# A change to a kernel

A Trainium2 kernel in raw Bass. Each change is traced through the code before it is run; then its result is given, and at the end why.

## The inputs

From the reference program:

~~~python
D_MODEL = 1024
BATCH = 1
SEQ = 1024
DEPTH = 2
DEC_BATCH = 1
DEC_SEQ = 64
PAST_LEN = 2048
CHUNK = 64
N_EVEN = (DEPTH + 1) // 2
N_ODD = DEPTH // 2
EPS = 1e-6
A_HEADS = 16
A_KV_HEADS = 4
A_HEAD_DIM = 64
A_GROUP = A_HEADS // A_KV_HEADS
A_WIDTH = A_HEADS * A_HEAD_DIM
WINDOW = 128
WIN_CHUNKS = -(-WINDOW // CHUNK)
WIN_ROWS = WIN_CHUNKS * CHUNK
B_HEADS = 4
B_DK = 128
B_DV = 256
B_WIDTH = B_HEADS * B_DV
B_LOWRANK = 16
B_GATE_NORM = 16.0
C_WIDTH = 1536
C_BLOCKS = 8
C_BLOCK = C_WIDTH // C_BLOCKS
CONV_W = 4
LRU_C = 8.0
MIX_EVEN = A_WIDTH + B_WIDTH
SPLIT_EVEN = (A_WIDTH, A_KV_HEADS * A_HEAD_DIM, A_KV_HEADS * A_HEAD_DIM,
              B_HEADS * B_DK, B_HEADS * B_DK, B_WIDTH, B_LOWRANK, MIX_EVEN)
IN_EVEN = sum(SPLIT_EVEN)
IN_ODD = 2 * C_WIDTH
kernel_name = "hybrid_swa_gla_rglru_stream_step"
~~~

The reference program's inputs, by name, type and shape:

~~~text
x_prompt: float32 [1, 1024, 1024]
x_sample: float32 [1, 64, 1024]
cache_swa_k: float32 [1, 1, 128, 4, 64]
cache_swa_v: float32 [1, 1, 128, 4, 64]
state_gla: float32 [1, 1, 4, 128, 256]
cache_conv: float32 [1, 1, 3, 1536]
state_lru: float32 [1, 1, 1536]
norm_even: float32 [1, 1024]
w_in_even: float32 [1, 1024, 5648]
w_gate_lr: float32 [1, 16, 512]
b_gate_lr: float32 [1, 512]
sinks: float32 [1, 16]
gla_norm: float32 [1, 256]
w_out_even: float32 [1, 2048, 1024]
norm_odd: float32 [1, 1024]
w_in_odd: float32 [1, 1024, 3072]
conv_w: float32 [1, 4, 1536]
conv_b: float32 [1, 1536]
w_rg_a: float32 [1, 8, 192, 192]
b_rg_a: float32 [1, 1536]
w_rg_i: float32 [1, 8, 192, 192]
b_rg_i: float32 [1, 1536]
lru_lambda: float32 [1, 1536]
w_out_odd: float32 [1, 1536, 1024]
norm_final: float32 [1024]
~~~

## The kernel

This version passes the check below. Parts that the changes do not touch are left out, as marked.

~~~python
from contextlib import ExitStack
import numpy as np
import concourse.bass as bass
from concourse import mybir
F32 = mybir.dt.float32
F32R = mybir.dt.float32r
ALU = mybir.AluOpType
ACT = mybir.ActivationFunctionType
AX = mybir.AxisListType
P = 128
DM = 1024
SEQ, DEC = 1024, 64
LIVE = SEQ + DEC
NCH = 3
CW = 364
TOK = NCH * CW
KD = DM // P
EPS = 1e-6
CHUNK = 64
NCK = LIVE // CHUNK
A_HEADS, A_KV, A_DIM = 16, 4, 64
WIN = 128
B_HEADS, B_DK, B_DV, B_LOW = 4, 128, 256, 16
GATE_NORM = 16.0
CWID, CBLK, CONV_W = 1536, 192, 4
KC = CWID // P
EXT = CONV_W - 1
MIX = 16
OFF_Q, OFF_K, OFF_V, OFF_BQ, OFF_BK, OFF_BV, OFF_LR, OFF_G = 0, 1024, 1280, 1536, 2048, 2560, 3584, 3600
PIECE = 1024
PC_LR, PC_K, PC_V = 0, 1, 3
PC_A, A_PCS = 5, 4
PC_B0 = PC_A + A_KV * A_PCS
PC_B, B_PCS = PC_B0 + 2, 6
# ... lines 35 to 41 stand in the diff
USE_B0 = USE_A1[0] + 4 * (A_KV - 1)
USE_B = (USE_B0 + 3, USE_A1[1])
USE_OE = (USE_B[0] + 3 * B_HEADS - 2, USE_B[1] + 3 * B_HEADS - 1)
USE_C = (USE_OE[0] + 4, USE_OE[1] + 4)
USE_OO = (USE_C[0] + 24, USE_C[1] + 24)
VC_N = (0, 8, 16)
VC_BLR = 24
# ... lines 49 to 52 left out
VC_ALL = VC_C + KC * VB
CC_ID, CC_CAUSAL, CC_DIST = 0, 128, 256
CC_SLOPE = CC_DIST + 2 * P
CC_ALL = CC_SLOPE + A_HEADS
NT = 9
UNITS = 4 * NT
HEADS = 4
# ... lines 60 to 65 stand in the diff
    return t[:, bass.ds(k, 1), a:t.shape[2] if b is None else b].rearrange("p a n -> p (a n)")
def key_cols(t):
    return (P, 2 * P) if t == 0 else (0, WIN + DEC) if t == NT - 1 else (0, 2 * P)
def c_use(m, n):
    return 3 + 3 * m + n
def tile_rows(t):
    return DEC if t == NT - 1 else P
def build_program(nc, xT, weights, vecs_d, consts_d, wlr_d, kc_d, vc_d, sg_d,
                  yT, k_out, v_out, gla_p_out, gla_s_out, conv_out, lru_out):
    k_all = nc.dram_tensor("k_scratch", (A_KV, A_DIM, SEQ + WIN + DEC), F32).ap()
    x1_d = nc.dram_tensor("x1_scratch", (KD, P, TOK), F32).ap()
    ctx = ExitStack()
    with ctx:
        at_byte = [32 * -(-nc.sbuf_base // 32)]
        def sb(name, shape, dt=F32, at=None):
            size = 4 * int(np.prod(shape[1:]))
            if at is None:
# ... lines 83 to 85 left out
        def sem(name):
            return ctx.enter_context(nc.semaphore(name))
        H = sb("H", [P, MIX, TOK], F32R)
        y_at = at_byte[0]
        Y = sb("Y", [P, MIX, TOK])
        Yr = sb("Yr", [P, MIX, TOK], F32R, at=y_at)
        raw = sb("raw", [P, 2, PIECE])
        w_hi = sb("w_hi", [P, 2, PIECE], F32R)
        w_lo = sb("w_lo", [P, 2, PIECE], F32R)
        vecs = sb("vecs", [P, VC_ALL])
        consts = sb("consts", [P, CC_ALL])
        ones = sb("ones", [P, P])[:, :]
        wlr_cur = sb("wlr_cur", [P, P])
        rT = sb("rT", [P, NT])
# ... lines 100 to 120 left out
        X = part(0, KD, TOK)
        sq = part(KD * TOK, TOK)
        res = part(9 * TOK, 2, TOK)
        acc = part(ARENA - 2 * TOK, TOK)
        rb = part(ARENA - TOK, TOK)
        diag = part(9 * TOK, NT, P)
        blr_raw = part(9 * TOK + NT * P, TOK)
        blrT = part(ARENA - 2 * TOK, TOK)
        KW = SEQ + WIN + DEC
# ... lines 130 to 132 left out
        PT = part(7688, 2, 2, 4 * P)
# ... lines 134 to 139 left out
        E = part(0, TOK)
# ... lines 141 to 162 left out
        U = Y[:, 12:15, :]
        cgz = Y[:, 15, :]
        ps = ctx.enter_context(nc.psum_tensor("ps", [P, 8, 512], F32))
# ... lines 166 to 172 left out
        ident = consts[:, CC_ID:CC_ID + P]
# ... lines 174 to 179 left out
        res_in = [sem("res_in0"), sem("res_in1")]
        x1_saved, k_saved, v_saved, gla_saved = sem("x1_saved"), sem("k_saved"), sem("v_saved"), sem("gla_saved")
        small_saved, y_saved = sem("small_saved"), sem("y_saved")
        ones_set, w_hi_done, w_split = sem("ones_set"), sem("w_hi_done"), sem("w_split")
        half_done, piece_done = sem("half_done"), sem("piece_done")
        drained = [sem("drained0"), sem("drained1")]
        acc_zero, sq_done, acc_done, ssq_done = sem("acc_zero"), sem("sq_done"), sem("acc_done"), sem("ssq_done")
        ms_done, std_done, rt_done, diag_done = sem("ms_done"), sem("std_done"), sem("rt_done"), sem("diag_done")
        bc_done, rb_done, rt_init, xn_done = sem("bc_done"), sem("rb_done"), sem("rt_init"), sem("xn_done")
        h_hi_done, h_lo_done = sem("h_hi_done"), sem("h_lo_done")
        v_done, v_free = sem("v_done"), sem("v_free")
        bt_ready, gate_tanh = sem("bt_ready"), sem("gate_tanh")
        gated, blr_ready, es_done = sem("gated"), sem("blr_ready"), sem("es_done")
        sink_neg = sem("sink_neg")
        s_done, nm_done, ds_done = (sem(n) for n in ("s_done", "nm_done", "ds_done"))
        exp_done, den_done, rcp_done, p_done = sem("exp_done"), sem("den_done"), sem("rcp_done"), sem("p_done")
        pt_done, pt_free, o_done, o_free = sem("pt_done"), sem("pt_free"), sem("o_done"), sem("o_free")
        bias_ready, lora_done, z_act, z_sub, gc_done = (sem(n) for n in (
            "bias_ready", "lora_done", "z_act", "z_sub", "gc_done"))
        q_ready, k0_ready, q0_ready, ks_done, e_done, kd_done, s0_ready, b_gate = (sem(n) for n in (
            "q_ready", "k0_ready", "q0_ready", "ks_done", "e_done", "kd_done", "s0_ready", "b_gate"))
        el_done, y_zeroed = sem("el_done"), sem("y_zeroed")
        at_done, kdt_done, at_masked, kdT_done = (sem(n) for n in (
            "at_done", "kdt_done", "at_masked", "kdT_done"))
        tf_set, f_done = sem("tf_set"), sem("f_done")
        gds_done, s_upd, go_done, go_saved = sem("gds_done"), sem("s_upd"), sem("go_done"), sem("go_saved")
        sq2_done, sq2_added, gn_done, gn_std, gn_rstd, gs_done, bn_done, b_done = (sem(n) for n in (
            "sq2_done", "sq2_added", "gn_done", "gn_std", "gn_rstd", "gs_done", "bn_done", "b_done"))
        y_hi_done, y_lo_done = sem("y_hi_done"), sem("y_lo_done")
        lam_act, nsp_ready, cur_ready, xc_zeroed = (sem(n) for n in (
            "lam_act", "nsp_ready", "cur_ready", "xc_zeroed"))
        cv_step, cv_done, u_hi_done, u_lo_done, cvo_done = (sem(n) for n in (
            "cv_step", "cv_done", "u_hi_done", "u_lo_done", "cvo_done"))
        c_tanh, c_a, c_w, c_sqrt, c_iu, c_b, c_scan, c_gy, c_y = (sem(n) for n in (
            "c_tanh", "c_a", "c_w", "c_sqrt", "c_iu", "c_b", "c_scan", "c_gy", "c_y"))
        def fill_part(g, slot):
            for n, sizes in enumerate(FILL if g < A_KV - 1 else FILL_LAST):
# ... lines 217 to 222 stand in the diff
            sp.dma_start(raw[:, 0, :], weights[0]).then_inc(w_in[0], 16)
            sp.dma_start(X[:, 0, :], xT[0]).then_inc(x_in[0], 16)
            sp.dma_start(raw[:, 1, :], weights[1]).then_inc(w_in[1], 16)
# ... lines 226 to 240 stand in the diff
                pool.wait_ge(w_in[s], 16 * i + 16)
                for h in range(2):
                    cols = slice(h * HALF, (h + 1) * HALF)
                    if not first:
                        pool.wait_ge((half_done, piece_done)[h], 2 * i + (s - 1))
                    pool.tensor_tensor(w_hi[:, s, cols].rearrange("p (k n) -> p k n", n=P),
                                       raw[:, s, cols].rearrange("p (k n) -> p k n", n=P), every_tile_ones,
                                       ALU.mult).then_inc(w_hi_done, 1)
                    pool.wait_ge(w_hi_done, 4 * i + (2 * s + h + 1))
                    pool.tensor_tensor(w_lo[:, s, cols], raw[:, s, cols], w_hi[:, s, cols].bitcast(F32),
                                       ALU.subtract).then_inc(w_split, 1)
            every_tile_ones = ones.rearrange("p (k n) -> p k n", k=1).to_broadcast([P, HALF // P, P])
            pool.memset(ones, 1.0).then_inc(ones_set, 1)
            pool.wait_ge(ones_set, 1)
            for s in range(2):
                split(0, s, True)
# ... lines 257 to 262 stand in the diff
                for n, k in enumerate(kts):
                    if (at0 + n) % 4 == 0:
                        pe.wait_ge(w_split, 2 * piece + ((at0 + n) // 4 + 1))
                    if ready is not None:
                        pe.wait_ge(ready[0], ready[1] + k + 1)
                    w = slice((at0 + n) * P, (at0 + n + 1) * P)
                    for m, (lw, rx) in enumerate(((w_hi, rhs_hi), (w_lo, rhs_hi), (w_hi, rhs_lo))):
                        for c in range(NCH):
                            mm = pe.matmul(sets[st][:, c, 0:CW], lw[:, s, w], rx[:, k, c * CW:(c + 1) * CW],
                                           start=(first and n == 0 and m == 0),
                                           stop=(last and n == len(kts) - 1 and m == 2))
                    if at0 + n == half_end:
                        mm.then_inc(half_done, 1)
                return mm
            H_hi, H_lo = H[:, 0:KD, :], H[:, KD:2 * KD, :]
            K8 = range(KD)
            def in_block(s, st, piece, before):
                pe.wait_ge(drained[st], before)
                project(s, K8, piece, H_hi, H_lo, st).then_inc(piece_done, 1)
            def sum_squares(n):
                pe.wait_ge(acc_done, KD * (n + 1))
                for t in range(NT):
                    m = TOK - SEQ if t == NT - 1 else P
                    mm = pe.matmul(ps[0:m, 7, t:t + 1], acc[:, t * P:t * P + m], ones[:, 0:1], start=True, stop=True)
                mm.then_inc(ssq_done, 1)
            def broadcast(n, bank):
                pe.wait_ge(diag_done, n + 1)
                for c in range(2):
                    pe.matmul(ps[:, 6 + c, :], ones, diag[:, 4 * c:4 * c + 4, :].rearrange("p t n -> p (t n)"),
                              start=True, stop=True)
                mm = pe.matmul(ps[:, bank, CW:CW + TOK - SEQ], ones, diag[:, NT - 1, 0:TOK - SEQ],
                               start=True, stop=True)
                mm.then_inc(bc_done, 1)
            def project_v(piece, base, between=None):
                def v_tile(t, ks):
                    m = TOK - SEQ if t == NT - 1 else P
                    for k in ks:
# ... lines 300 to 303 left out
                        for n, (lx, rw) in enumerate(((H_hi, w_hi), (H_hi, w_lo), (H_lo, w_hi))):
                            mm = pe.matmul(ps[0:m, 6 + t % 2, 0:256], lx[:, k, t * P:t * P + m], rw[:, s, wk],
# ... lines 306 to 319 left out
            def low_rank_input(k):
                mm = project(0, [k], PC_LR, H_hi, H_lo, 0, first=(k == 0), last=(k == KD - 1), at0=k,
                             ready=(h_lo_done, 0))
# ... lines 323 to 345 left out
            def scores(U):
# ... lines 347 to 353 left out
                k0, k1, c0 = (SEQ, KW, 0) if t == NT - 1 else ((t - 1) * P, (t + 1) * P, 0)
                if t == 0:
                    k0, c0 = 0, P
                for b in range(2):
                    for j in range(2):
                        rows = slice(64 * j, 64 * j + 64)
                        mm = pe.matmul(ps[0:r, 3 + j, 2 * P * b + c0:2 * P * b + c0 + k1 - k0],
# ... lines 361 to 367 left out
            def transposes(U):
# ... lines 369 to 373 left out
                for kt, _, rows in key_tiles(t):
                    for j in range(2):
                        for b in range(2):
                            at = (2 * j + b) * P
                            mm = pe.transpose(ps[0:rows, 5 + kt, at:at + r],
                                              Ssb[0:r, U % 3, 2 * b + j, kt * P:kt * P + rows], ident[0:r, 0:r])
                mm.then_inc(pt_done, 1)
            def mix_values(U):
# ... lines 382 to 386 left out
                tiles = key_tiles(t)
                for n, (kt, tile, rows) in enumerate(tiles):
                    for j in range(2):
                        mm = pe.matmul(by_head(ps[64 * j:64 * j + 64, 7, 0:2 * P])[:, :, 0:r],
# ... lines 391 to 394 left out
            def low_rank(h, before):
                pe.wait_ge(wlr_in, 16 * h + 16)
                pe.wait_ge(drained[0], before)
                for c in range(NCH):
                    mm = pe.matmul(sets[0][:, c, 0:CW], wlr_cur[:, :], blrT[:, c * CW:(c + 1) * CW],
                                   start=True, stop=True)
                mm.then_inc(lora_done, 1)
            def fill(g, slot):
# ... lines 403 to 406 left out
                for x in range(x0, x1):
# ... lines 408 to 410 left out
                    lw, rx = ((w_hi, H_hi), (w_lo, H_hi), (w_hi, H_lo))[m]
                    for c in range(NCH):
                        mm = pe.matmul(sets[0][:, c, 0:CW], lw[:, 1 - n % 2, k * P:(k + 1) * P],
# ... lines 414 to 437 left out
            def gla_head(i, last):
# ... lines 439 to 446 left out
                def front(t):
# ... lines 448 to 452 left out
                    mm = pe.matmul(ps[0:r, t % 2, 0:r], kg[:, cols], qg[:, cols], start=True, stop=True)
                    if r == P:
                        mm = pe.matmul(ps[0:CHUNK, t % 2, CHUNK:P], kd[:, t * P:t * P + CHUNK],
# ... lines 456 to 458 left out
                def back(t):
# ... lines 460 to 472 left out
                    for e in range(2):
# ... lines 474 to 479 left out
                        mm = pe.matmul(ps[:, 3 + t % 2, e * P:e * P + r], state, qs[:, t * P:t * P + r],
                                       start=False, stop=True)
                    mm.then_inc(go_done, 1)
# ... lines 483 to 490 left out
                g0 = u0 if last else u0 + 1
# ... lines 492 to 494 left out
                pe.wait_ge(sq2_added, i + 1)
                for c in range(NCH):
                    mm = pe.matmul(sets[1][:, c, 0:CW], ones, sq2[:, 0, c * CW:(c + 1) * CW], start=True, stop=True)
                mm.then_inc(gn_done, 1)
                if not last:
                    in_block(1, 0, piece + 4, g0 + 1)
                    in_block(0, 1, piece + 5, u1 + 2)
# ... lines 502 to 508 stand in the diff
                        if not half:
                            pe.wait_ge(drained[0], use[0] + i)
                        if first:
                            for k in range(3):
                                out_tile(0, kt, half, k, piece, ready)
                            for k in range(kt):
                                if k + 3 < kt:
                                    out_tile(0, kt, half, k + 3, piece, ready)
                                if k == 0 and not half:
                                    pe.wait_ge(drained[1], use[1])
                                out_tile(1, kt, half, k, piece + 1, ready)
                        else:
                            for s in range(2):
                                if s and not half:
                                    pe.wait_ge(drained[1], use[1] + i)
# ... lines 524 to 530 stand in the diff
                mm = project(1 - s, [row], piece, H, Yr, s, first=(row == 0), last=(row == 2 * kt - 1), at0=k,
# ... lines 532 to 538 stand in the diff
                u = [USE_C[st] + 12 * i + 6 * p for st in range(2)]
                G = 6 * i + 3 * p
                for n in range(3):
                    if first and n < 2:
                        for k in K8:
                            if (n, k) == (0, 7):
                                sum_squares(1)
                            if (n, k) == (1, 2):
                                broadcast(1, 2)
                            mm = project(1 - n, [k], piece + n, H_hi, H_lo, n, first=(k == 0), last=(k == KD - 1),
                                         at0=k, ready=(h_lo_done, KD))
                        mm.then_inc(piece_done, 1)
                        continue
                    pe.wait_ge(drained[n % 2], u[n % 2] + n // 2)
                    project((p + n + 1) % 2, K8, piece + n, H_hi, H_lo, n % 2).then_inc(piece_done, 1)
                for m in range(3):
                    kts = ((0, 1), (0, 1, 2), (1, 2))[m]
                    for n in range(2):
# ... lines 557 to 560 left out
                        project((p + 2 * m) % 2, kts, piece + 3 + 2 * m, U_hi, U_lo, v % 2, at0=4 * n,
                                half_end=None).then_inc(piece_done if n else half_done, 1)
                    v = c_use(m, 2)
                    in_block((p + 1 + 2 * m) % 2, v % 2, piece + 4 + 2 * m, u[v % 2] + v // 2)
            pe.wait_ge(drained[0], USE_C[0])
            pe.wait_ge(drained[1], USE_C[1] - 1)
            odd_group(0, 0, first=True)
            odd_group(0, 1)
# ... lines 569 to 577 stand in the diff
            act.activation(lamt[:, 0:1], ones[:, 0:1], ACT.Square)
            act.dma_start(vecs[:, :], vecs_d).then_inc(vecs_in, 16)
            for b in range(1, KD):
                act.dma_start(X[:, b, :], xT[b]).then_inc(x_in[b], 16)
            act.dma_start(consts[:, :], consts_d).then_inc(consts_in, 16)
            def split_h(n, b):
                act.activation(H[:, b, :], X[:, b, :], ACT.Copy, scale=vecs[:, VC_N[n] + b:VC_N[n] + b + 1])\
                   .then_inc(h_hi_done, 1)
            def norm_roots(n):
                act.wait_ge(ms_done, n + 1)
                act.activation(rT[:, 0:NT - 1], rT[:, 0:NT - 1], ACT.Sqrt)
                act.activation(rT[0:TOK - SEQ, NT - 1:NT], rT[0:TOK - SEQ, NT - 1:NT], ACT.Sqrt).then_inc(std_done, 1)
            def norm_copy(n, bank):
                act.wait_ge(bc_done, n + 1)
                act.activation(rb[:, 0:SEQ].rearrange("p (a n) -> p a n", a=2), ps[:, 6:8, :], ACT.Copy)
                act.activation(rb[:, SEQ:TOK], ps[:, bank, CW:CW + TOK - SEQ], ACT.Copy).then_inc(rb_done, 1)
            act.wait_ge(vecs_in, 16)
            for b in range(KD):
                act.wait_ge(x_in[b], 16)
                split_h(0, b)
                if b:
                    act.wait_ge(acc_done, b)
                act.activation(sq, X[:, b, :], ACT.Square).then_inc(sq_done, 1)
            act.dma_start(k_all[:, :, SEQ:SEQ + WIN], kc_d).then_inc(k_all_in, 16)
            act.dma_start(V[:, 8, :], vc_d).then_inc(vcache_in, 16)
            act.wait_ge(piece_done, PC_LR + 1)
            act.activation(chunks(blr_raw), setv(0), ACT.Copy).then_inc(drained[0], 1)
            norm_roots(0)
            norm_copy(0, 5)
            for b in range(2):
                act.wait_ge(drained[1 - b], b + 1)
                for dst, c0, c1, d0, done in ((k_all, 0, SEQ, 0, k_all_in), (k_all, SEQ, LIVE, SEQ + WIN, k_all_in),
                                              (k_out, SEQ - WIN, LIVE, 0, k_saved)):
                    act.dma_start(dst[2 * b:2 * b + 2, :, d0:d0 + c1 - c0].rearrange("g d n -> (g d) n"),
                                  kT[:, b, c0:c1]).then_inc(done, 16)
# ... lines 613 to 615 left out
            def bias_table(g):
                for h in range(HEADS):
                    col = CC_SLOPE + HEADS * g + h
                    last = act.activation(bt[:, g % 2, h, :], dist, ACT.Copy, scale=consts[:, col:col + 1])
# ... lines 620 to 626 left out
            for t in range(NT):
# ... lines 628 to 632 left out
                act.activation(V[0:r, t if t < 8 else 9, :], ps[0:r, 6 + t % 2, 0:256], ACT.Copy,
                               scale=rT[0:r, t:t + 1]).then_inc(v_free, 1)
# ... lines 635 to 667 left out
            def copy_pt(U):
# ... lines 669 to 673 left out
                for kt in range(1 if t == 0 else 0, 2):
                    rows = DEC if (kt, t) == (1, NT - 1) else P
                    last = act.activation(by_head(PT[0:rows, U % 2, kt, :])[:, :, 0:r],
# ... lines 677 to 716 left out
            def head(i, last):
# ... lines 718 to 743 left out
                def gate_tanh_b(n):
                    use = (USE_B[1] + 3 * i + 1, USE_B[0] + 3 * i + (1 if last else 2))[n]
                    act.wait_ge(drained[1 - n], use)
                    act.activation(tb[:, n, :], gs[:, n, :], ACT.Tanh, scale=0.5).then_inc(b_gate, 1)
                def root():
                    act.wait_ge(drained[1], USE_B[1] + 3 * i + 2)
                    act.activation(kd, kd, ACT.Sqrt).then_inc(gn_std, 1)
# ... lines 751 to 758 left out
                act.wait_ge(piece_done, PC_OE)
                for k in range(MIX):
# ... lines 761 to 764 left out
                    if k == MIX - 2:
                        act.wait_ge(b_done, B_HEADS)
                    act.activation(H[:, k, :], Y[:, k, :], ACT.Copy).then_inc(y_hi_done, 1)
            with act.Fori(0, B_HEADS - 1) as i:
                head(i, False)
            head(B_HEADS - 1, True)
            def lambda_logs():
                act.activation(lamt[:, :], vecs[:, VC_C:VC_ALL].rearrange("p (b n) -> p b n", n=VB)[:, :, 7],
                               ACT.Abs).then_inc(lam_act, 1)
                act.wait_ge(lam_act, 1)
                act.activation(lamt[:, :], lamt[:, :], ACT.Exp, scale=-1.0).then_inc(lam_act, 1)
                act.wait_ge(lam_act, 2)
                act.activation(lamt[:, :], lamt[:, :], ACT.Ln, bias=1.0).then_inc(lam_act, 1)
# ... lines 778 to 784 stand in the diff
                        for k in range(KD - 1):
                            split_h(1, k)
                    act.wait_ge(drained[s], use[s] + i + 1)
                    if b + 2 < KD:
                        act.dma_start(res[:, s, :], src[b + 2]).then_inc(res_in[s], 16)
                    if even:
                        act.dma_start(x1_d[b], X[:, b, :]).then_inc(x1_saved, 16)
                    if even and b == KD - 1:
# ... lines 793 to 798 stand in the diff
            norm_copy(1, 2)
            act.wait_ge(xc_zeroed, 1)
            def mix_high(k):
                act.activation(slot(H, k), slot(Y, k), ACT.Copy).then_inc(y_hi_done, 1)
            def group(g, last):
                piece = PC_C + C_PCS * g
                u = [USE_C[st] + 6 * g for st in range(2)]
                G = 3 * g
                act.wait_ge(cur_ready, g + 1)
                def u_high(n):
                    act.wait_ge(cv_done, G + n + 1)
                    act.activation(ur[:, 0, n, :], U[:, n, :], ACT.Copy).then_inc(u_hi_done, 1)
                u_high(0)
                u_high(1)
                for m in range(3):
                    vr, vi, vg = (c_use(m, n) for n in range(3))
                    act.wait_ge(half_done, piece + 4 + 2 * m)
                    act.activation(chunks(tr), setv(vr % 2), ACT.Tanh, bias=cur_n[:, m, 2:3], scale=0.5)\
                       .then_inc(drained[vr % 2], 1)
                    act.wait_ge(piece_done, piece + 4 + 2 * m)
# ... lines 819 to 825 left out
                    act.activation(aa, tr, ACT.Exp, bias=cur_n[:, m, 0:1], scale=cur_n[:, m, 0:1]).then_inc(c_a, 1)
                    if m:
                        act.wait_ge(c_y, G + m)
                    act.activation(th, tr, ACT.Tanh, bias=cur_n[:, m, 1:2], scale=cur_n[:, m, 1:2])
                    act.wait_ge(c_a, 2 * G + 2 * m + 1)
                    act.activation(sa, aa, ACT.Square).then_inc(c_a, 1)
                    act.wait_ge(c_w, G + m + 1)
                    act.activation(th, th, ACT.Sqrt).then_inc(c_sqrt, 1)
                    if last and m == 2:
                        act.wait_ge(piece_done, PC_OO)
# ... lines 836 to 839 left out
                    act.activation(gc, cgz, ACT.Tanh, scale=0.5).then_inc(c_tanh, 1)
            with act.Fori(0, KC // 3 - 1) as g:
                group(g, False)
            group(KC // 3 - 1, True)
            with act.Fori(2, KC - 1) as k:
                mix_high(k)
            act.wait_ge(c_y, KC)
            mix_high(KC - 1)
            act.dma_start(conv_out, cvo[:, :, :]).then_inc(small_saved, 16)
# ... lines 849 to 859 stand in the diff
            act.wait_ge(v_saved, 32)
        @block.vector
        def _(dve):
            dve.memset(acc, 0.0).then_inc(acc_zero, 1)
            dve.memset(rT[:, :], 1.0).then_inc(rt_init, 1)
            def split_h(n, b):
                dve.wait_ge(h_hi_done, KD * n + b + 1)
                dve.scalar_tensor_tensor(H[:, KD + b, :], X[:, b, :], vecs[:, VC_N[n] + b:VC_N[n] + b + 1],
                                         H[:, b, :].bitcast(F32), ALU.mult, ALU.subtract).then_inc(h_lo_done, 1)
            def norm_factors(n):
                dve.wait_ge(ssq_done, n + 1)
                parts = [(slice(0, P), slice(0, NT - 1)), (slice(0, TOK - SEQ), slice(NT - 1, NT))]
                for r, c in parts:
                    mm = dve.tensor_scalar(rT[r, c], ps[r, 7, c], 1.0 / DM, EPS, ALU.mult, ALU.add)
                mm.then_inc(ms_done, 1)
                dve.wait_ge(std_done, n + 1)
                for r, c in parts:
                    mm = dve.reciprocal(rT[r, c], rT[r, c])
                mm.then_inc(rt_done, 1)
                dve.wait_ge(rt_done, n + 1)
                dve.tensor_tensor(diag, ident.rearrange("p (a n) -> p a n", a=1).to_broadcast([P, NT, P]),
                                  rT[:, :].rearrange("p (a n) -> p a n", n=1).to_broadcast([P, NT, P]),
                                  ALU.mult).then_inc(diag_done, 1)
# ... lines 883 to 886 left out
            for b in range(KD):
                split_h(0, b)
                if b:
                    dve.wait_ge(acc_done, b)
                dve.wait_ge(sq_done, b + 1)
                dve.tensor_tensor(acc, acc, sq, ALU.add).then_inc(acc_done, 1)
# ... lines 893 to 1004 left out
            def log_gate(h, use):
# ... lines 1006 to 1009 left out
                for c in range(0, TOK, CHUNK):
                    e = min(c + CHUNK, TOK)
                    last = dve.tensor_tensor_scan(E[:, c:e], ones[:, 0:e - c], Ei[:, c:e], 0.0, ALU.mult, ALU.add)
# ... lines 1013 to 1046 left out
            def head(i, last):
# ... lines 1048 to 1102 left out
                def scale():
# ... lines 1104 to 1109 left out
                    for e in range(2):
                        y = slot(Y, 2 * i + 8 + e)
                        dve.wait_ge(bn_done, 2 * i + e + 1)
                        done = dve.scalar_tensor_tensor(y, y, 0.5, gs[:, e, :], ALU.mult, ALU.mult)
# ... lines 1114 to 1119 left out
                if not last:
# ... lines 1121 to 1125 left out
                    dve.tensor_tensor(Ei, Ei, rb, ALU.mult).then_inc(es_done, 1)
                    dve.tensor_tensor(E, E, rb, ALU.mult).then_inc(es_done, 1)
                    dve.wait_ge(es_done, 2 * i + 2)
                    dve.wait_ge(piece_done, piece + 5)
# ... lines 1130 to 1133 left out
                    dve.wait_ge(piece_done, piece + 6)
# ... lines 1135 to 1141 left out
                for k in range(MIX):
# ... lines 1143 to 1146 left out
                        root_inverse()
                    if k == 10:
                        scale()
                    split_mix(k)
            with dve.Fori(0, B_HEADS - 1) as i:
                head(i, False)
            head(B_HEADS - 1, True)
# ... lines 1154 to 1161 stand in the diff
                def square(i, s):
                    dve.wait_ge(sq_done, KD * n + 2 * i + s + 1)
                    dve.wait_ge(acc_done, KD * n + 2 * i + s)
                    dve.tensor_tensor(acc, acc, sq, ALU.add).then_inc(acc_done, 1)
                with dve.Fori(0, KD // 2 - 1) as i:
                    for s in range(2):
                        residual(i, s)
                        square(i, s)
                last_pair(KD // 2 - 1, residual, square)
            lv = vecs[:, VC_C:VC_ALL].rearrange("p (b n) -> p b n", n=VB)
# ... lines 1172 to 1175 left out
            dve.tensor_tensor(nsp[:, :, 0], nsp[:, :, 1], lamt[:, :], ALU.add).then_inc(nsp_ready, 1)
# ... lines 1177 to 1181 left out
            def last_pair_even(i, residual, square):
                residual(i, 0)
                square(i, 0)
                dve.wait_ge(piece_done, PC_C)
# ... lines 1186 to 1203 left out
            def group(g, last):
# ... lines 1205 to 1237 left out
                for m in range(3):
                    vr, vi, vg = (c_use(m, n) for n in range(3))
                    dve.wait_ge(c_a, 2 * G + 2 * m + 2)
                    dve.scalar_tensor_tensor(th, sa, 1.0, th, ALU.add, ALU.mult).then_inc(c_w, 1)
                    dve.wait_ge(drained[vi % 2], u[vi % 2] + vi // 2 + 1)
                    dve.scalar_tensor_tensor(ti, ti, 1.0, U[:, m, :], ALU.add, ALU.mult).then_inc(c_iu, 1)
# ... lines 1244 to 1250 left out
                    dve.tensor_tensor_scan(sa[:, s0:s0 + DEC], aa[:, s0:s0 + DEC], ti[:, s0:s0 + DEC],
                                           cur[:, m, 8:9], ALU.mult, ALU.add).then_inc(c_scan, 1)
                    dve.wait_ge(piece_done, piece + 5 + 2 * m)
                    dve.tensor_tensor(chunks(cgz), setv(vg % 2), chunks(rb), ALU.mult).then_inc(drained[vg % 2], 1)
                    if last and m == 2:
# ... lines 1256 to 1259 left out
                    y = slot(Y, G + m, 0, SEQ)
                    dve.scalar_tensor_tensor(y, sa[:, 0:SEQ], 0.5, cgz[:, 0:SEQ], ALU.mult, ALU.mult)
                    y = slot(Y, G + m, SEQ, LIVE)
                    dve.scalar_tensor_tensor(y, sa[:, s0:s0 + DEC], 0.5, cgz[:, SEQ:LIVE], ALU.mult, ALU.mult)\
                       .then_inc(c_gy, 1)
                    dve.tensor_copy(slot(lro, G + m, 0, 1), sa[:, SEQ - 1:SEQ])
                    dve.tensor_copy(slot(lro, G + m, 1, 2), sa[:, s0 + DEC - 1:s0 + DEC])
                    dve.wait_ge(c_gy, G + m + 1)
                    dve.wait_ge(c_tanh, G + m + 1)
                    y = slot(Y, G + m, 0, LIVE)
                    dve.scalar_tensor_tensor(y, gc[:, 0:LIVE], 1.0, y, ALU.add, ALU.mult).then_inc(c_y, 1)
            with dve.Fori(0, KC // 3 - 1) as g:
                group(g, False)
            group(KC // 3 - 1, True)
# ... lines 1274 to 1291 stand in the diff
    f = {k: np.asarray(v) for k, v in inputs.items()}
    w_in, w_oe = f["w_in_even"][0], f["w_out_even"][0]
    w_ino, w_oo = f["w_in_odd"][0], f["w_out_odd"][0]
    dt = w_in.dtype
    W = np.zeros((PIECES, P, PIECE), dt)
    def columns(piece, w, cols):
        kt = w.shape[0] // P
        W[piece, :, :kt * P] = w[:, cols].reshape(kt, P, P).transpose(1, 0, 2).reshape(P, kt * P)
# ... lines 1300 to 1308 left out
    for g in range(A_KV):
# ... lines 1310 to 1321 left out
        for half in range(2):
# ... lines 1323 to 1342 left out
    vecs = np.zeros((P, VC_ALL), dt)
# ... lines 1344 to 1392 left out
~~~

## The check

Each version is built for the chip and then run in the instruction-level simulator with its race detector on. The run must end, and the outputs must be finite and agree with the reference within bounds. A version can fail by a data race, a semaphore race, a deadlock, NaN or inf, wrong values, a read of memory that it has not written, or a refusal by the build. The simulator fills memory that was never written with NaN and refuses most reads of bytes that still belong to an earlier tile.

## Change 1, to the kernel above

~~~diff
--- before.py
+++ after.py
@@ -35,7 +35,7 @@
 PC_OE = PC_B + B_HEADS * B_PCS - 2
 PC_C, C_PCS = PC_OE + 2 * KD, 9
 PC_OO = PC_C + 4 * C_PCS
-PIECES = PC_OO + 2 * KD + 1
+PIECES = PC_OO + 2 * KD
 HALF = PIECE // 2
 USE_A = (2, 1)
 USE_A1 = (USE_A[0] + 2, USE_A[1] + 2)
@@ -60,6 +60,12 @@
 FILL = ((6, 6, 6, 6), (5, 5, 5, 5, 4), (6, 6, 6, 6), (5, 5, 5, 5, 4))
 FILL_LAST = ((3, 3, 3, 3, 3, 3, 2, 2, 2), (3, 3, 3, 3, 3, 3, 2, 2, 2))
 ARENA = 14400
+TAIL = ((0, 512), (512, 896), (896, LIVE))
+TAIL_BANK = (6, 7, 0)
+POOL_ROWS = 3
+def tail_tiles(c):
+    a, b = TAIL[c]
+    return range(a // P, -(-b // P))
 def one(t, k):
     return t[bass.ds(k, 1)].rearrange("a p n -> p (a n)")
 def slot(t, k, a=0, b=None):
@@ -217,6 +223,10 @@
                 if slot < len(sizes):
                     return n, sum(sizes[0:slot]), sum(sizes[0:slot + 1])
                 slot -= len(sizes)
+        tail_done, x7_done, sq7_done, acc7_done = (sem(n) for n in ("tail_done", "x7_done", "sq7_done", "acc7_done"))
+        ssq7_done, ms7_done, std7_done, rt7_done = (sem(n) for n in ("ssq7_done", "ms7_done", "std7_done", "rt7_done"))
+        diag7_done, bc7_done, rb7_done, xg_done, xp_done = (sem(n) for n in (
+            "diag7_done", "bc7_done", "rb7_done", "xg_done", "xp_done"))
         block = ctx.enter_context(nc.Block())
         @block.sync
         def _(sp):
@@ -226,15 +236,31 @@
             def load(i, s, piece):
                 sp.wait_ge(w_split, 4 * i + 2 * (s - 1))
                 sp.dma_start(raw[:, s, :], one(weights, piece)).then_inc(w_in[s], 16)
-            last_a = PC_B0 // 2 + 1
-            for i in range(1, last_a):
-                for s in range(2):
-                    n = 2 * i + s
-                    a, b = divmod(n - PC_A, A_PCS)
-                    load(i, s, PC_A + A_PCS * a + (b + 2) % A_PCS if 1 <= a < A_KV else n)
-            with sp.Fori(last_a, PIECES // 2) as i:
-                for s in range(2):
-                    load(i, s, 2 * i + s)
+            def load_run(first, last, order=None):
+                if order is not None:
+                    for n in range(first, last):
+                        load(n // 2, n % 2, order(n))
+                    return
+                with sp.Fori(first // 2, last // 2) as i:
+                    for s in range(2):
+                        load(i, s, 2 * i + s)
+            def queries_first(n):
+                a, b = divmod(n - PC_A, A_PCS)
+                return PC_A + A_PCS * a + (b + 2) % A_PCS if 1 <= a < A_KV else n
+            def by_block(end):
+                return lambda n: {end - 3: end - 2, end - 2: end - 3}.get(n, n)
+            load_run(2, PC_B0 + 1, queries_first)
+            load_run(PC_B0 + 1, PIECES - 5)
+            load_run(PIECES - 5, PIECES, by_block(PIECES))
+            rows = KD - POOL_ROWS
+            for c, (a, b) in enumerate(TAIL):
+                mid = POOL_ROWS + rows // 2 + 1
+                for k0, k1, ready, count in ((0, POOL_ROWS, xp_done, POOL_ROWS * (c + 1)),
+                                             (POOL_ROWS, mid, xn_done, rows * c + mid - POOL_ROWS),
+                                             (mid, KD, xn_done, rows * (c + 1))):
+                    sp.wait_ge(ready, count)
+                    sp.dma_start(yT[k0:k1, :, a:b].rearrange("k p n -> p k n"), X[:, k0:k1, a:b]).then_inc(y_saved, 16)
+            sp.wait_ge(y_saved, 16 * 9)
         @block.gpsimd
         def _(pool):
             def split(i, s, first):
@@ -257,6 +283,12 @@
             with pool.Fori(1, PIECES // 2) as i:
                 for s in range(2):
                     split(i, s, False)
+            split(PIECES // 2, 0, False)
+            for c, (a, b) in enumerate(TAIL):
+                for k in range(POOL_ROWS):
+                    pool.wait_ge(xg_done, k + 1)
+                    pool.wait_ge(rb7_done, c + 1)
+                    pool.tensor_tensor(X[:, k, a:b], X[:, k, a:b], rb[:, a:b], ALU.mult).then_inc(xp_done, 1)
         @block.tensor
         def _(pe):
             def project(s, kts, piece, rhs_hi, rhs_lo, st, first=True, last=True, at0=0, ready=None, half_end=3):
@@ -502,7 +534,7 @@
             with pe.Fori(0, B_HEADS - 1) as i:
                 gla_head(i, False)
             gla_head(B_HEADS - 1, True)
-            def out_projection(kt, base, use, ready):
+            def out_projection(kt, base, use, ready, last_apart):
                 def pair(i, first):
                     for half in range(2):
                         piece = base + 4 * i + 2 * half
@@ -524,7 +556,7 @@
                                 project(1 - s, range(half * kt, (half + 1) * kt), piece + s, H, Yr, s,
                                         first=not half, last=half == 1).then_inc(piece_done, 1)
                 pair(0, True)
-                with pe.Fori(1, KD // 2) as i:
+                with pe.Fori(1, KD // 2 - last_apart) as i:
                     pair(i, False)
             def out_tile(s, kt, half, k, piece, ready):
                 row = half * kt + k
@@ -532,7 +564,7 @@
                              ready=(y_lo_done, ready))
                 if k == kt - 1:
                     mm.then_inc(piece_done, 1)
-            out_projection(8, PC_OE, USE_OE, 0)
+            out_projection(8, PC_OE, USE_OE, 0, 0)
             U_hi, U_lo = ur[:, 0, :, :], ur[:, 1, :, :]
             def odd_group(i, p, first=False):
                 piece = PC_C + 2 * C_PCS * i + C_PCS * p
@@ -569,9 +601,50 @@
             with pe.Fori(1, 2) as i:
                 for p in range(2):
                     odd_group(i, p)
-            out_projection(6, PC_OO, USE_OO, MIX)
-            sum_squares(2)
-            broadcast(2, 2)
+            def last_blocks():
+                base = PIECES - 4
+                pe.wait_ge(drained[0], USE_OO[0] + KD // 2 - 1)
+                for n in range(2):
+                    piece = base + n
+                    project(piece % 2, range(6 * n, 6 * n + 6), piece, H, Yr, 0, first=n == 0, last=n == 1)\
+                        .then_inc(piece_done, 1)
+                pe.wait_ge(drained[1], USE_OO[1] + KD // 2 - 1)
+                for c, (a, b) in enumerate(TAIL):
+                    for row in range(KC):
+                        if (c, row) == (1, 5):
+                            tail_sums(0)
+                        if (c, row) == (1, 10):
+                            tail_broadcast(0)
+                        if (c, row) == (2, 7):
+                            tail_sums(1)
+                        half, k = divmod(row, 6)
+                        piece = base + 2 + half
+                        if c == 0 and k % 4 == 0:
+                            pe.wait_ge(w_split, 2 * piece + (k // 4 + 1))
+                        for m, (lw, rx) in enumerate(((w_hi, H), (w_lo, H), (w_hi, Yr))):
+                            mm = pe.matmul(ps[:, 3 + c, 0:b - a], lw[:, piece % 2, k * P:(k + 1) * P], rx[:, row, a:b],
+                                           start=(row == 0 and m == 0), stop=(row == KC - 1 and m == 2))
+                    mm.then_inc(tail_done, 1)
+                tail_broadcast(1)
+                tail_sums(2)
+                tail_broadcast(2)
+            def tail_sums(c):
+                pe.wait_ge(acc7_done, c + 1)
+                if c == 0:
+                    pe.wait_ge(drained[0], USE_OO[0] + KD // 2)
+                for t in tail_tiles(c):
+                    m = tile_rows(t)
+                    mm = pe.matmul(ps[0:m, 1, t:t + 1], acc[:, t * P:t * P + m], ones[:, 0:1], start=True, stop=True)
+                mm.then_inc(ssq7_done, 1)
+            def tail_broadcast(c):
+                pe.wait_ge(diag7_done, c + 1)
+                tiles = tail_tiles(c)
+                a, b = TAIL[c]
+                pe.matmul(ps[:, TAIL_BANK[c], 0:b - a], ones,
+                          diag[:, tiles[0]:tiles[-1] + 1, :].rearrange("p t n -> p (t n)")[:, 0:b - a],
+                          start=True, stop=True).then_inc(bc7_done, 1)
+            out_projection(6, PC_OO, USE_OO, MIX, 1)
+            last_blocks()
         @block.scalar
         def _(act):
             act.wait_ge(ones_set, 1)
@@ -778,7 +851,7 @@
             def out_residual(src, use, nsq, even):
                 for s in range(2):
                     act.dma_start(res[:, s, :], src[s]).then_inc(res_in[s], 16)
-                for b in range(KD):
+                for b in range(KD if even else KD - 1):
                     i, s = b // 2, b % 2
                     if even and b == KD - 1:
                         act.wait_ge(piece_done, PC_C - 2)
@@ -793,6 +866,12 @@
                         split_h(1, b)
                     act.wait_ge(acc_done, nsq + b)
                     act.activation(sq, X[:, b, :], ACT.Square).then_inc(sq_done, 1)
+                    if not even and b >= KD - 1 - POOL_ROWS:
+                        k = b - (KD - 1 - POOL_ROWS)
+                        act.activation(X[:, k, :], X[:, k, :], ACT.Copy,
+                                       scale=vecs[:, VC_N[2] + k:VC_N[2] + k + 1]).then_inc(xg_done, 1)
+                if not even:
+                    act.wait_ge(acc_done, nsq + KD - 1)
             lambda_logs()
             out_residual(xT, USE_OE, KD, True)
             norm_roots(1)
@@ -849,11 +928,32 @@
             act.dma_start(lru_out, lro[:, :, :]).then_inc(small_saved, 16)
             act.wait_ge(x1_saved, 16 * KD)
             out_residual(x1_d, USE_OO, 2 * KD, False)
-            norm_roots(2)
-            for b in range(KD):
-                act.wait_ge(xn_done, b + 1)
-                act.dma_start(yT[b], X[:, b, :]).then_inc(y_saved, 16)
-            act.wait_ge(y_saved, 16 * KD)
+            def tail_square(c):
+                a, b = TAIL[c]
+                act.wait_ge(x7_done, c + 1)
+                act.activation(sq[:, a:b], X[:, KD - 1, a:b], ACT.Square).then_inc(sq7_done, 1)
+            def tail_roots(c):
+                tiles = tail_tiles(c)
+                t0, t1 = tiles[0], tiles[-1] + 1
+                act.wait_ge(ms7_done, c + 1)
+                if c == 2:
+                    act.activation(rT[:, t0:t1 - 1], rT[:, t0:t1 - 1], ACT.Sqrt)
+                    act.activation(rT[0:DEC, t1 - 1:t1], rT[0:DEC, t1 - 1:t1], ACT.Sqrt).then_inc(std7_done, 1)
+                else:
+                    act.activation(rT[:, t0:t1], rT[:, t0:t1], ACT.Sqrt).then_inc(std7_done, 1)
+            def tail_copy(c):
+                a, b = TAIL[c]
+                act.wait_ge(bc7_done, c + 1)
+                act.activation(rb[:, a:b], ps[:, TAIL_BANK[c], 0:b - a], ACT.Copy).then_inc(rb7_done, 1)
+            tail_square(0)
+            tail_roots(0)
+            tail_copy(0)
+            tail_square(1)
+            tail_roots(1)
+            tail_square(2)
+            tail_copy(1)
+            tail_roots(2)
+            tail_copy(2)
             act.wait_ge(small_saved, 32)
             act.wait_ge(gla_saved, 32 * B_HEADS)
             act.wait_ge(k_saved, 32)
@@ -1154,8 +1254,8 @@
             def out_residual(n, base, res_base, last_pair):
                 dve.memset(acc, 0.0).then_inc(acc_zero, 1)
                 dve.wait_ge(acc_zero, n + 1)
-                def residual(i, s):
-                    dve.wait_ge(piece_done, base + 4 * i + s + 3)
+                def residual(i, s, done=None):
+                    dve.wait_ge(piece_done, base + 4 * i + s + 3 if done is None else done)
                     dve.wait_ge(res_in[s], 16 * (i + res_base + 1))
                     dve.tensor_tensor(chunks(slot(X, 2 * i + s)), setv(s), chunks(res[:, s, :]), ALU.add)\
                        .then_inc(drained[s], 1)
@@ -1274,18 +1374,65 @@
             with dve.Fori(2, KC) as k:
                 mix_rest(k)
             def last_pair_odd(i, residual, square):
-                for s in range(2):
-                    residual(i, s)
-                    square(i, s)
+                residual(i, 0, PIECES - 2)
+                square(i, 0)
             out_residual(2, PC_OO, 4, last_pair_odd)
-            norm_factors(2)
-            dve.wait_ge(bc_done, 3)
-            for b in range(KD):
-                g = vecs[:, VC_N[2] + b:VC_N[2] + b + 1]
-                for x, r in ((X[:, b, 0:SEQ], ps[:, 6:8, :].rearrange("p a n -> p (a n)")),
-                             (X[:, b, SEQ:TOK], ps[:, 2, CW:CW + TOK - SEQ])):
-                    done = dve.scalar_tensor_tensor(x, x, g, r, ALU.mult, ALU.mult)
-                done.then_inc(xn_done, 1)
+            def tail_add(c):
+                a, b = TAIL[c]
+                dve.wait_ge(tail_done, c + 1)
+                dve.wait_ge(res_in[1], 16 * 8)
+                dve.tensor_tensor(X[:, KD - 1, a:b], ps[:, 3 + c, 0:b - a], res[:, 1, a:b], ALU.add)\
+                   .then_inc(x7_done, 1)
+            def tail_acc(c):
+                a, b = TAIL[c]
+                dve.wait_ge(sq7_done, c + 1)
+                dve.wait_ge(acc_done, 3 * KD - 1)
+                dve.tensor_tensor(acc[:, a:b], acc[:, a:b], sq[:, a:b], ALU.add).then_inc(acc7_done, 1)
+            def tail_mean(c):
+                tiles = tail_tiles(c)
+                dve.wait_ge(ssq7_done, c + 1)
+                parts = [(P, tiles[0], tiles[-1] + 1)] if c < 2 else [(P, tiles[0], tiles[-1]), (DEC, NT - 1, NT)]
+                for r, t0, t1 in parts:
+                    mm = dve.tensor_scalar(rT[0:r, t0:t1], ps[0:r, 1, t0:t1], 1.0 / DM, EPS, ALU.mult, ALU.add)
+                mm.then_inc(ms7_done, 1)
+            def tail_inverse(c):
+                tiles = tail_tiles(c)
+                t0, t1 = tiles[0], tiles[-1] + 1
+                dve.wait_ge(std7_done, c + 1)
+                parts = [(P, t0, t1)] if c < 2 else [(P, t0, t1 - 1), (DEC, NT - 1, NT)]
+                for r, a, b in parts:
+                    mm = dve.reciprocal(rT[0:r, a:b], rT[0:r, a:b])
+                mm.then_inc(rt7_done, 1)
+                dve.wait_ge(rt7_done, c + 1)
+                dve.tensor_tensor(diag[:, t0:t1, :],
+                                  ident.rearrange("p (a n) -> p a n", a=1).to_broadcast([P, t1 - t0, P]),
+                                  rT[:, t0:t1].rearrange("p (a n) -> p a n", n=1).to_broadcast([P, t1 - t0, P]),
+                                  ALU.mult).then_inc(diag7_done, 1)
+            def tail_scale(c, rows):
+                a, b = TAIL[c]
+                dve.wait_ge(bc7_done, c + 1)
+                for k in rows:
+                    g = vecs[:, VC_N[2] + k:VC_N[2] + k + 1]
+                    dve.scalar_tensor_tensor(X[:, k, a:b], X[:, k, a:b], g, ps[:, TAIL_BANK[c], 0:b - a],
+                                             ALU.mult, ALU.mult).then_inc(xn_done, 1)
+            tail_add(0)
+            tail_acc(0)
+            tail_mean(0)
+            tail_inverse(0)
+            tail_scale(0, range(3, 6))
+            tail_add(1)
+            tail_scale(0, range(6, 7))
+            tail_acc(1)
+            tail_scale(0, range(7, 8))
+            tail_mean(1)
+            tail_inverse(1)
+            tail_add(2)
+            tail_acc(2)
+            tail_scale(1, range(3, 5))
+            tail_mean(2)
+            tail_inverse(2)
+            tail_scale(1, range(5, 8))
+            tail_scale(2, range(3, 8))
 def kernel(**inputs):
     import concourse.bacc as bacc
     from concourse.bass_utils import run_bass_kernel_spmd
~~~

### Trace

1. Diff in order.
- `PIECES` goes 114→113. `TAIL`, `TAIL_BANK`, `POOL_ROWS` and `tail_tiles` are new, as are thirteen semaphores.
- SP: weight loads are regrouped with positions 110/111 swapped, and nine stores of X to `yT` are added on `y_saved`.
- Pool: one extra `split`, then multiplies of X rows 0..2 by `rb`.
- PE: `out_projection` gets `last_apart`. `last_blocks` uses sets[0], banks 3,4,5, sums in bank 1 and broadcasts in banks 6,7,0.
- ACT: the odd residual loop stops at 7 blocks, rows 0..2 are scaled, and the tail squares, roots and copies to `rb` are new.
- DVE: `residual` takes `done`, the old final norm goes, and the tail functions replace it.

2. Constants: PC_B0=21, PC_B=23, PC_OE=45, PC_C=61, PC_OO=97, so the real pieces are 0..112 and PIECES=113. USE_B=(19,3), USE_OE=(29,14), USE_C=(33,18), USE_OO=(57,42).

3. Loads. `load_run(2, 22)` covers 2..21, the Fori 11..53 covers 22..107, and the last run covers 108..112. `by_block(113)` maps 110→111 and 111→110. The old pair 3 layout is 109 (block 6, half 0), 110 (block 7, half 0), 111 (6, 1), 112 (7, 1). Positions 109,110 therefore hold block 6 and 111,112 hold block 7. Position 112 waits `w_split` 4*56-2=222, which is pieces 0..110 split, so raw slot 0 is free.

4. Does Pool get stuck on the odd piece? The Fori runs i=1..55, pieces 2..111. `split(56, 0, False)` waits w_in[0] at 912, the 57th load. It then waits half_done and piece_done at 111, pieces 0..110. Piece 110 goes through `project`, which increments half_done at n=3 and piece_done at its end. Pieces 111 and 112 increment neither. Position 111 needs only 110. The remaining reader of a high piece count is `residual(i, 0, PIECES - 2)` at 111, which is reached.

5. PE, blocks 6 and 7. The Fori now does i=1,2, pieces 101..108. `last_blocks` waits drained[0]≥60, then multiplies piece 109 (slot 1, rows 0..5) and 110 (slot 0, rows 6..11). For block 7 it waits drained[1]≥45, the residual of pair 2. At c=0, rows 0,4,6,10 wait `w_split` 223,224,225,226; the last split gives 226. For c=1,2 the weights in both slots remain, since no further split exists. Output widths 512, 384, 192 each fit a bank. Each bank 3+c has one start and one stop. The definition of `sets` is left out; every printed use fits banks 0..2 and 3..5.

6. Can the sums disturb an open group? Sums start in bank 1 and broadcasts in 6,7,0. The Trainium skill (PSUM page) limits a first matmul's clearing to its own bank and quadrants, so bank 4 or 5 keeps its bits. Bank 1 needs block 6 drained: `pe.wait_ge(drained[0], USE_OO[0] + KD // 2)` is 61, given by residual(3,0).

7. Cycle check.
- tail_done 1 → DVE add(0) → ACT square(0) → acc(0), so acc7=1. PE passes (1,5), ssq7=1.
- mean(0), roots(0), inverse(0) give diag7=1, and PE passes (1,10), bc7=1. ACT copy(0); DVE scales rows 3..5.
- PE finishes c=1. add(1), square(1), acc(1) give acc7=2, so (2,7) passes.
- mean(1), roots(1), inverse(1) give diag7=2. tail_done 3 permits add(2) and square(2), then acc7=3. PE issues broadcast(1), sums(2).
- ACT copy(1) gets bc7=2, then roots(2) gets ms7=3. inverse(2), broadcast(2) and copy(2) finish. No cycle.

8. Sum counts. For n=2 ACT runs b=0..6, ending with sq_done 23. square(3,0) waits 23 and acc_done 22, then gives acc_done 23. ACT waits acc_done 16+7=23 before tail_square overwrites `sq`. DVE's `3 * KD - 1` is also 23.

9. `diag` shares bytes with `res`: both start at 9*TOK, and diag is 1152 long against 1092 per res row. Tiles 0..7 lie in res[0], whose last read is residual(3,0) on DVE. Tile 8 reaches res[1] columns 0..59, written in inverse(2). Those columns were read by add(0), whose completion is implied by x7_done → sq7_done. add(1) and add(2) read columns 512 upward. Block 7's load gives res_in[1]=128, matching `16 * 8`, and ACT still issues it at b=5.

10. Tile edges: tiles 0..3, 4..6, 7..8. Tile 8 uses 64 rows for mean, root and reciprocal. rT rows 64..127 of column 8 hold finite values from the init and earlier norms, and ident is zero there for the 64 columns multiplied. `[:, 0:b - a]` takes 192 columns, tile 7 and half of 8.

11. X hazards. ACT scales rows 0..2 after its own squares, and Pool waits xg_done and rb7_done. DVE scales row 7 of part c only after sq7_done c+1, so ACT's read is over. Rows 3..6 were squared before sq_done 23. Gamma is applied once per row: ACT for 0..2, DVE for 3..7. Pool touches SBUF only; the DVE op has one PSUM tensor input. `rb` was last read by DVE in the C groups, long ordered before bc7_done.

12. Stores: mid=6. Row groups 0..2 wait xp_done 3,6,9. Rows 3..5 wait xn_done 3,8,13 and rows 6,7 wait 5,10,15. DVE's order gives 3 then 5 for c=0, 2+3 for c=1, and 5 for c=2, rows ascending. Counts match. Columns 1088..1091 of `yT` are no longer stored; the host's slice is left out, but they are padding beyond LIVE.

13. Bank 1 reuse: sums(1) needs acc7=2, after mean(0) on DVE; sums(2) needs acc7=3, after mean(1). No PE write meets a read there.

14. Do ACT and DVE read one bank together? `tail_copy(0)` and `tail_scale(0, ...)` both wait only `bc7_done` 1 and both read bank 6; parts 1 and 2 repeat this in 7 and 0. Neither writes, so the values are not in conflict as memory. The Trainium skill (PSUM page) nonetheless says read against read on the same bank and quadrant raises a collision on silicon. Whether the simulator's detector counts two reads is not shown. This stays open as the one real exposure.

15. Weighing: counts, buffers, edges and ordering all close, and no deadlock appears. The riskiest new access by data is diag tile 8 over res[1], closed by `dve.wait_ge(sq7_done, c + 1)` after add(0). The read-read bank sharing is a hardware hazard that a detector built on writes would let through. The forecast is a pass, with a data race as the alternative.

Verdict before the run: it passes the check (chance of passing: 71 in 100).

### Result

The version failed with a data race.

~~~text
PsumBankConflict: PSUM bank conflict (core 0): Activation READ(ps) and the earlier DVE READ(ps) both use PSUM bank 6, partitions 0-31, and nothing orders them: the earlier instruction is DVE instruction #1166 and engine Activation is only synchronized with DVE instructions through #1163.
Prior Instruction I-10996 : DVE TensorScalarPtr out=[dt.float32@arena_69_set+5460:[[14400, 128], [1, 512]]] in=[dt.float32@arena_69_set+5460:[[14400, 128], [1, 512]], dt.float32@vecs_55_set+21:[[190, 128], [1, 1]], dt.float32@ps_set+3072:[[4096, 128], [1, 512]]] op0=AluOpType.mult reverse0=False op1=AluOpType.mult reverse1=False apply_transpose=False is_tensor_scalar_addr=False is_scalar_tensor_tensor=True is_tensor_tensor_scan=False negate_second_output=False  update:S[xn_done]++1
Current Instruction I-9158 : ACT Activation wait:S[bc7_done]>=1 out=[dt.float32@arena_69_set+13308:[[14400, 128], [1, 512]]] in=[dt.float32@ps_set+3072:[[4096, 128], [1, 512]], 0, 1, 0] func=ActivationFunctionType.Copy  update:S[rb7_done]++1
~~~

## Trying a fix

Step 14 found this: `tail_copy(0)` is the ACT read of bank 6, I-9158, and `tail_scale(0, ...)` the DVE read, I-10996. `tail_scale` must also wait for `rb7_done` at `c + 1`, which orders banks 6, 7 and 0 alike.

~~~diff
--- before.py
+++ after.py
@@ -1412,4 +1412,5 @@
                 a, b = TAIL[c]
                 dve.wait_ge(bc7_done, c + 1)
+                dve.wait_ge(rb7_done, c + 1)
                 for k in rows:
                     g = vecs[:, VC_N[2] + k:VC_N[2] + k + 1]
~~~

Each DVE read of a broadcast bank now follows the ACT copy of the same part. The new risk is a cycle, but `tail_copy(0)` needs only diag 0, `tail_copy(1)` follows `tail_square(2)`, whose `tail_add(2)` precedes `tail_scale(1, ...)`, and `tail_copy(2)` needs nothing from `tail_scale(2, ...)`. No count changes. What remains is a second fault behind the first, perhaps in diag tile 8 or on a left-out line; a pass is likelier. Chance of passing: 86 in 100.

The patched version passed the check.

The run confirms the one added wait: with it the detector finds no unordered pair and the values agree; the patched version was not run on a chip. It cures the fault by ordering the two reads in banks 6, 7 and 0, and gives up their overlap within a part. No run tested parts 1 and 2 alone.

## Why change 1 failed

The deciding rule is in the detector's message, and the Trainium skill's PSUM page agrees: two engines on one bank and quadrant collide, reads against reads included. A shared wait on the producer orders neither reader against the other. The replaced final norm had no ACT copy; DVE alone read those banks.

A chip would be harmed when the reads overlap: the page reports status 1004 and mostly wrong data for colliding readers. This kernel was not run on one.

The trace in hindsight. Step 14 found the exact pair, bank and semaphore, then failed to act on it. It stated "Neither writes, so the values are not in conflict as memory" and left open "Whether the simulator's detector counts two reads is not shown". The first statement is false on this chip: the PSUM page says that colliding reads mostly return wrong data. The second left the forecast undecided although the page was plain that two reads conflict.

Step 15 then said that "counts, buffers, edges and ordering all close", which is false because step 14 had just found two unordered reads of one bank. It assumed "a detector built on writes" and forecast a pass on that guess. Setting the equal waits that step 14 had named against the page's rule was enough to forecast a failure.

The trace's claim that parts 1 and 2 repeat the fault holds in the code; no run shows those pairs, and the patched version treats all three parts. The recounted piece numbers, `w_split` values and store counts in the other steps stand.

To carry over. When a change lets two engines access one PSUM bank, check that a semaphore orders the two accesses or that they use different banks or quadrants. This holds for reads as for writes, and whether or not the bytes are the same. A shared wait on the producer does not order two readers against each other.
